# A change to a kernel

A Trainium2 kernel in raw Bass. Each change is traced through the code before it is run; then its result is given, and at the end why.

## The inputs

From the reference program:

~~~python
D_MODEL = 1024
BATCH = 1
SEQ = 512
DEPTH = 1
DEC_BATCH = 8
DEC_SEQ = 1
PAST_LEN = 4096
PAGE_SIZE = 128
D_A = D_MODEL
D_B = D_MODEL
D_C = D_MODEL
K_A = 3
K_B = 31
CHUNK = 128
C_GROUPS = 8
C_HEAD = D_C // C_GROUPS
N_BRANCH = 3
SPLIT_WIDTHS = (D_A, D_A, D_A, D_B, D_B, D_C, D_C, N_BRANCH * D_MODEL)
D_IN_TOTAL = 3 * D_A + 2 * D_B + 2 * D_C + N_BRANCH * D_MODEL
N_EXPERTS = 16
N_EXPERT_GROUPS = 4
EXPERTS_PER_GROUP = N_EXPERTS // N_EXPERT_GROUPS
TOP_K = 2
D_EXPERT = D_MODEL // 2
ALPHA = (2 * DEPTH) ** 0.25
BETA = (8 * DEPTH) ** -0.25
LN_EPS = 1e-5
kernel_name = 'parallel_conv_chunkmlp_moe_decode_step'
_drawn_inputs = setup_inputs
def setup_inputs(seed: int = 0) -> dict:
    key = jax.random.key(seed)
    ks = iter(jax.random.split(key, 40))
    f32 = jnp.float32
    def nrm(shape, scale):
        return jax.random.normal(next(ks), shape, f32) * scale
    return {
        'x_prompt': nrm((BATCH, SEQ, D_MODEL), 1.0),
        'x_sample': nrm((DEC_BATCH, DEC_SEQ, D_MODEL), 1.0),
        'state_conv_a': nrm((DEPTH, DEC_BATCH, K_A - 1, D_A), 1.0),
        'state_conv_b': nrm((DEPTH, DEC_BATCH, K_B - 1, D_B), 1.0),
        'w_in': nrm((DEPTH, D_MODEL, D_IN_TOTAL), D_MODEL ** -0.5),
        'conv_a_w': nrm((DEPTH, K_A, D_A), K_A ** -0.5),
        'w_a_out': nrm((DEPTH, D_A, D_MODEL), BETA * D_A ** -0.5),
        'conv_b_w': nrm((DEPTH, K_B, D_B), K_B ** -0.5),
        'conv_b_bias': nrm((DEPTH, D_B), 0.02),
        'norm_b_g': 1.0 + nrm((DEPTH, D_B), 0.1),
        'norm_b_b': nrm((DEPTH, D_B), 0.02),
        'w_b_out': nrm((DEPTH, D_B, D_MODEL), BETA * D_B ** -0.5),
        'v_norm_g': 1.0 + nrm((DEPTH, D_C), 0.1),
        'v_norm_b': nrm((DEPTH, D_C), 0.02),
        'w_spatial': nrm((DEPTH, C_GROUPS, CHUNK, CHUNK), CHUNK ** -0.5),
        'b_spatial': 1.0 + nrm((DEPTH, C_GROUPS, CHUNK), 0.1),
        'w_c_out': nrm((DEPTH, D_C, D_MODEL), BETA * D_C ** -0.5),
        'w_o': nrm((DEPTH, D_MODEL, D_MODEL), BETA * D_MODEL ** -0.5),
        'ln1_g': 1.0 + nrm((DEPTH, D_MODEL), 0.1),
        'ln1_b': nrm((DEPTH, D_MODEL), 0.02),
        'router_w': nrm((D_MODEL, N_EXPERTS), D_MODEL ** -0.5),
        'router_b': nrm((N_EXPERTS,), 0.01),
        'expert_w_gate': nrm((DEPTH, N_EXPERTS, D_MODEL, D_EXPERT), D_MODEL ** -0.5),
        'expert_w_up': nrm((DEPTH, N_EXPERTS, D_MODEL, D_EXPERT), D_MODEL ** -0.5),
        'expert_w_down': nrm((DEPTH, N_EXPERTS, D_EXPERT, D_MODEL), BETA * D_EXPERT ** -0.5),
        'ln2_g': 1.0 + nrm((DEPTH, D_MODEL), 0.1),
        'ln2_b': nrm((DEPTH, D_MODEL), 0.02),
    }
def setup_inputs(seed=0):
    import zlib
    import numpy as np
    out = dict(_drawn_inputs(seed))
    spreads = {}
    factors = {'norm_b_b': 8.0, 'v_norm_b': 2.778, 'ln2_b': 2.816, 'conv_b_bias': 3.829}
    for name, (base, spread) in spreads.items():
        noise = np.random.default_rng([zlib.crc32(name.encode()), seed]).standard_normal(out[name].shape)
        drawn = base * np.exp(spread * noise) if base else spread * noise
        out[name] = __import__('jax').numpy.asarray(drawn.astype(out[name].dtype))
    for name, factor in factors.items():
        out[name] = (out[name] * factor).astype(out[name].dtype)
    return out
~~~

## The kernel

This version passes the check below. Parts that the changes do not touch are left out, as marked.

~~~python
# ... lines 1 to 4 stand in the diff
F32R = mybir.dt.float32r
BF16 = mybir.dt.bfloat16
I32 = mybir.dt.int32
ALU = mybir.AluOpType
ACT = mybir.ActivationFunctionType
AX = mybir.AxisListType
P = 128
D = 1024
KB = D // P
TP, TS = 512, 8
T = TP + TS
HALF = T // 2
NTB = 5
KA, KC = 3, 31
E, EF = 16, 512
FB = EF // P
GROUPS, PER_GROUP = 4, 4
CH = 4
# ... lines 23 to 30 left out
A_BG, A_CG, A_H, B_VAL, B_GATE, C_U, C_V, G_A, G_B, G_C = (D * i for i in range(10))
R_CONVB, R_CONVA, R_BIAS, R_NBG, R_NBB, R_VG, R_VB, R_L1G, R_L1B, R_STA = 0, 31, 34, 35, 36, 37, 38, 39, 40, 41
NROWS = R_STA + 2 * TS
N_S1 = 0
N_GA = N_S1 + 6 * KB
N_U = N_GA + 2 * KB
N_GC = N_U + KB
N_GB = N_GC + 2 * KB
N_WO = N_GB + 2 * KB
N_END = N_WO + KB
ROUNDS = [("rows", 1), ("sb0", 0), ("sb1", 1), ("ws0", 0), ("ws1", 1),
# ... lines 42 to 48 stand in the diff
BEFORE = {name: next((n for n, t in reversed(ROUNDS[:i]) if t == tile), None) for i, (name, tile) in enumerate(ROUNDS)}
class Tally:
    def __init__(self, eng, sem, start=0):
        self.eng, self.sem, self.base, self.n, self.var = eng, sem, start, 0, None
    def inc(self, ins):
        ins.then_inc(self.sem, 1)
# ... lines 55 to 58 left out
    def wait(self, lag=0):
        self.eng.wait_ge(self.sem, self.value(lag))
    def enter(self, i, per):
        self.outer, self.per, self.var, self.n0 = self.n, per, i * per, self.n
    def leave(self, count):
        assert self.n - self.n0 == self.per, (self.n - self.n0, self.per)
        self.var, self.n = None, self.n0 + self.per * count
def rep(ap, axis, n):
    v = ap.unsqueeze(axis)
    shape = list(v.shape)
    shape[axis] = n
    return v.to_broadcast(shape)
def build(nc, x_prompt, x_sample, state_conv_a, state_conv_b, w_in, conv_a_w, w_a_out, conv_b_w, conv_b_bias,
# ... lines 72 to 76 left out
    in_v = w_in[0].rearrange("(k p) n -> p k n", p=P)
    a_out_v = w_a_out[0].rearrange("(k p) n -> p k n", p=P)
    b_out_v = w_b_out[0].rearrange("(k p) n -> p k n", p=P)
    c_out_v = w_c_out[0].rearrange("(k p) n -> p k n", p=P)
    o_v = w_o[0].rearrange("(k p) n -> p k n", p=P)
# ... lines 82 to 84 left out
    with ExitStack() as ctx:
# ... lines 86 to 95 left out
        def place(name, where, shape, dt=F32, plus=0):
            return nc.alloc_sbuf_tensor_at(name, shape, dt, offset=at[where] + plus)
        def sb(name, shape, dt=F32):
            size = 1
            for n in shape[1:]:
                size *= n
            region(name, size * (2 if dt == BF16 else 4))
            return place(name, name, shape, dt)
        def sem(name):
            return ctx.enter_context(nc.semaphore(name))
        p_hi, p_lo = place("p_hi", "P_HI", [P, KB, T], F32R), place("p_lo", "P_LO", [P, KB, T], F32R)
        q_hi, q_lo = place("q_hi", "Q_HI", [P, KB, T], F32R), place("q_lo", "Q_LO", [P, KB, T], F32R)
        x_hi, x_lo = place("x_hi", "X_HI", [P, KB, T], F32R), place("x_lo", "X_LO", [P, KB, T], F32R)
        cb = place("cb", "CB", [P, KB, T])
        v = place("v", "V", [P, KB, T])
        m = place("m", "M", [P, KB, T])
# ... lines 112 to 118 stand in the diff
        w_lo = place("w_lo", "RING", [P, 2, KB, P], F32R, plus=4 * D * 4)
        x_tok = place("x_tok", "V", [P, 4, D])
        rows = place("rows", "M", [NROWS, D])
        xs_tok = place("xs_tok", "M", [TS, D], plus=D * 4)
# ... lines 123 to 138 left out
        ev = [sb(f"ev{i}", [P, T]) for i in range(5)]
# ... lines 140 to 147 left out
        ident = sb("ident", [P, P])
        mean_w = sb("mean_w", [P, P])
# ... lines 150 to 154 left out
        std = sb("std", [P, T])
        sums_b = acc_b
        sums = acc_a
        eps_t = sb("eps_t", [P, 2])
        rw = sb("rw", [P, KB, E])
        rb = sb("rb", [P, E])
# ... lines 161 to 163 left out
        probs, oh1, oh2, t1, t2, posm = (place(f"router{i}", "b_pad", [P, NTB, E], plus=i * NTB * E * 4) for i in range(6))
# ... lines 165 to 177 left out
        y_out = place("y_out", "b_pad", [C, D], plus=6 * NTB * E * 4)
        u = place("u", "ws_t", [C, EF], plus=2016)
        u_hi = place("u_hi", "ev4", [P, FB, C], F32R, plus=C * 4)
        u_lo = place("u_lo", "par", [P, FB, C], F32R)
# ... lines 182 to 187 stand in the diff
        pr = [ctx.enter_context(nc.psum_tensor(f"pr{i}", [P, 2, 512], F32)) for i in range(2)]
        work = [ctx.enter_context(nc.psum_tensor(f"work{i}", [P, 2, 512], F32)) for i in range(2)]
        xs_in, rows_in, states_in, spatial_in, late_in = (sem(n) for n in ("xs_in", "rows_in", "states_in", "spatial_in", "late_in"))
# ... lines 191 to 194 left out
        w_rounded = sem("w_rounded")
        w_split = sem("w_split")
        proj_done = sem("proj_done")
        evacuated = sem("evacuated")
        gated = sem("gated")
        round_done = sem("round_done")
# ... lines 201 to 207 stand in the diff
        v_ready = sem("v_ready")
        tails_ready = sem("tails_ready")
        tails_out = sem("tails_out")
        vt_ready = sem("vt_ready")
        a_split, b_split, c_split, merged_split = sem("a_split"), sem("b_split"), sem("c_split"), sem("merged_split")
        conv_done = sem("conv_done")
        b_normed, b_sig = sem("b_normed"), sem("b_sig")
        spatial_read = sem("spatial_read")
        h_ready = sem("h_ready")
        h_tok_ready = sem("h_tok_ready")
        h_stored = sem("h_stored")
        logits_ready, exp_ready = sem("logits_ready"), sem("exp_ready")
# ... lines 220 to 224 left out
        lg_turned, lg_ready = sem("lg_turned"), sem("lg_ready")
# ... lines 226 to 231 left out
        MATRICES = ("gate", "up", "down")
        class Pass:
            def __init__(self, tag):
# ... lines 235 to 237 left out
                self.landed = {k: [sem(tag + f"{k}_in{i}") for i in range(3)] for k in MATRICES}
                self.hi = {k: sem(tag + f"{k}_hi") for k in MATRICES}
                self.lo_dve = {k: sem(tag + f"{k}_lo_dve") for k in MATRICES}
                self.lo_pool = {k: sem(tag + f"{k}_lo_pool") for k in MATRICES}
                self.done = {k: sem(tag + f"{k}_done") for k in MATRICES}
                self.silu_ready, self.u_ready, self.y_ready = sem(tag + "silu"), sem(tag + "u"), sem(tag + "y_ready")
                self.u_turned, self.u_hi_ready, self.u_lo_ready = sem(tag + "u_turned"), sem(tag + "u_hi"), sem(tag + "u_lo")
                self.stored = sem(tag + "stored")
        first, further = Pass("first_"), Pass("more_")
# ... lines 247 to 254 stand in the diff
        def work_wait(eng, name):
            if BEFORE[name]:
                eng.wait_ge(*READ[BEFORE[name]])
# ... lines 258 to 268 left out
        def chunk(kind, slot, i, of=w_e):
            return of[kind][slot][:, i * CW:(i + 1) * CW]
        def rounded(kind, i, last=False):
            return ring[:, RING_AT["last" if last else kind][i]]
        def before_chunk(ps, kind, i, t, last=False):
# ... lines 274 to 281 left out
        def _(sp):
# ... lines 283 to 285 left out
            def load(slot, n, view, col):
                sp.wait_ge(w_split, n * 2 + 2)
                sp.sem_inc(loads_begun, 1)
                sp.dma_start(raw[:, slot], view[:, :, bass.ds(col, P)]).then_inc(raw_in[slot], 16)
# ... lines 290 to 302 left out
            def pairs(n0, gate, out_v):
                with sp.Fori(0, KB) as o:
                    load(0, o * 2 + n0, in_v, o * P + gate)
                    load(1, o * 2 + (n0 + 1), out_v, o * P)
            def singles(n0, view, col0):
                with sp.Fori(0, KB // 2) as i:
                    for s in range(2):
                        load(s, i * 2 + (n0 + s), view, i * 2 * P + (col0 + s * P))
            pairs(N_GA, G_A, a_out_v)
            singles(N_U, in_v, C_U)
# ... lines 313 to 319 stand in the diff
                sp.dma_start(w_e[kind][s][:].rearrange("p (k n) -> p k n", k=k), view[:, bass.ds(e * k, k), :]).then_inc(ps.landed[kind][s], 16)
            def reload(ps, s, e, kind, t):
                sp.wait_ge(ps.done[kind], t * CH + (2 * CH if kind == "down" else CH))
                expert_load(ps, s, e + 3, kind)
# ... lines 324 to 327 left out
                def step(e, m, third):
                    if m <= 12:
                        reload(ps, m % 3, e, "gate", e + n0)
                        reload(ps, m % 3, e, "up", e + n0)
                    if m:
                        if m <= 13:
                            reload(ps, (m - 1) % 3, e - 1, "down", e + n0 - 1)
                        store(ps, e - 1, e + n0 - 1, row0)
                each_tile(sp, step)
            def h_out():
                for b in range(NTB):
# ... lines 339 to 360 stand in the diff
            def load_back():
                sp.dma_start(h_back[:, 0:4, :], h_rows[0:TP, :].rearrange("(b p) n -> p b n", p=P)).then_inc(back_in, 16)
                sp.dma_start(h_back[0:TS, 4, :], h_rows[TP:T, :]).then_inc(back_in, 16)
# ... lines 364 to 366 left out
            with sp.If(n_max > C):
                store(first, E - 1, E - 1, 0)
                sp.wait_ge(first.stored, 16 * (E + 1))
# ... lines 370 to 394 left out
        def _(pool):
            chain = Tally(pool, pool_chain)
# ... lines 397 to 404 left out
            def lower(slot, n):
                for h in range(2):
                    k = slice(h * KB // 2, (h + 1) * KB // 2)
                    pool.wait_ge(w_rounded, n * 2 + (h + 1))
                    pool.tensor_tensor(w_lo[:, slot, k], raw[:, slot, k], w_hi[:, slot, k].bitcast(F32), ALU.subtract).then_inc(w_split, 1)
# ... lines 410 to 417 left out
            chain.wait()
            pool.affine_select(out=tri[:], in_=tri[:], compare_op=ALU.is_ge, fill=0.0, base=-1,
                               pattern=[[1, P]], channel_multiplier=-1)
            pool.iota(id_cols[:, :, 0], pattern=[[P, NTB]], base=0, channel_multiplier=0, allow_small_or_imprecise_dtypes=True)
            pool.iota(id_cols[:, :, 1], pattern=[[0, NTB]], base=0, channel_multiplier=1, allow_small_or_imprecise_dtypes=True)
# ... lines 423 to 432 stand in the diff
                pool.wait_ge(ps.ids_ready, t + 2)
                pool.wait_ge(ps.turned, t + 1)
# ... lines 435 to 437 left out
            def low_parts(ps, kind, s, t, last=False):
                for i in BY_POOL[kind]:
                    pool.wait_ge(ps.hi[kind], t * CH + (i + 1))
                    pool.tensor_tensor(chunk(kind, s, i, w_e_lo), chunk(kind, s, i), rounded(kind, i, last).bitcast(F32),
                                       ALU.subtract).then_inc(ps.lo_pool[kind], 1)
# ... lines 443 to 446 left out
                def step(e, m, third):
                    t = e + n0
                    if m == 0:
                        gather(ps, 1, t + 1)
                    low_parts(ps, "up", m % 3, t)
                    if m <= 13:
                        gather(ps, m, t + 2)
                    if m:
                        low_parts(ps, "down", (m - 1) % 3, t - 1)
                    if m < 15:
                        low_parts(ps, "gate", (m + 1) % 3, t + 1)
# ... lines 458 to 484 left out
        def _(act):
# ... lines 486 to 492 left out
            def evacuate(n, src, out, func=ACT.Copy):
                act.wait_ge(proj_done, n + 3)
                act.activation(out, src[:, :, 0:HALF], func).then_inc(evacuated, 1)
            def halves(ap):
                return ap.rearrange("p (h t) -> p h t", h=2)
# ... lines 498 to 503 left out
            def next_w(s, use, n):
                round_w(1 - s, use if s == 0 else use + 1, n + 1)
            def late_load(r):
# ... lines 507 to 510 left out
                if r == 3:
                    with nc.allow_non_contiguous_dma(reason="one weight per group"):
                        act.dma_start(w00[:].unsqueeze(2), w_spatial[0, :, 0, 0:1].partition_broadcast(P)).then_inc(spatial_in, 16)
                if r == 4:
                    act.dma_start(rw[:], router_w.rearrange("(k p) e -> p k e", p=P)).then_inc(late_in, 16)
                if r == 5:
                    act.dma_start(rb[:], router_b.partition_broadcast(P)).then_inc(late_in, 16)
            def column_block(j, with_loads=False):
                for r, (out, func, g) in enumerate(((halves(ev[0][:]), ACT.Sigmoid, 1), (halves(ev[1][:]), ACT.Copy, 1),
# ... lines 520 to 527 left out
                    else:
                        act.wait_ge(gated, j * 3 + g)
                    evacuate(n, pr[r % 2], out, func)
# ... lines 531 to 562 stand in the diff
                if k:
                    act.wait_ge(std_used, k)
                act.activation(halves(std[:]), work[TILE[name]][:, :, 0:HALF], ACT.Sqrt, bias=eps_t[:, 0:1]).then_inc(std_ready, 1)
            gate_pairs(N_GA, 0, 4)
# ... lines 567 to 570 left out
            for c in range(4):
                act.wait_ge(round_done, DONE[f"vt{c}"])
                act.activation(vt[:, c, :].rearrange("p (h t) -> p h t", h=2), work[TILE[f"vt{c}"]][:], ACT.Copy).then_inc(vt_ready, 1)
            for i, (name, k) in enumerate((("tailB", 38), ("tailA", 10), ("tailV", 8))):
                act.wait_ge(round_done, DONE[name])
                act.activation(tails[0:k, i, :].rearrange("p (h t) -> p h t", h=2), work[TILE[name]][0:k], ACT.Copy).then_inc(tails_ready, 1)
            act.wait_ge(tails_ready, 3)
            act.dma_start(new_b_prompt[0, 0], tails[0:30, 0, :]).then_inc(tails_out, 16)
            act.dma_start(new_b_sample[0, :, KC - 2, :], tails[30:38, 0, :]).then_inc(tails_out, 16)
            act.dma_start(new_a_prompt[0, 0], tails[0:2, 1, :]).then_inc(tails_out, 16)
            act.dma_start(new_a_sample[0, :, KA - 2, :], tails[2:10, 1, :]).then_inc(tails_out, 16)
# ... lines 582 to 612 stand in the diff
            def u_in(ps, t):
                act.wait_ge(ps.u_turned, t + 1)
                act.activation(u_hi[:].rearrange("p f t -> p (f t)"), pr[1][:, 0, 0:FB * C], ACT.Copy).then_inc(ps.u_hi_ready, 1)
            def rows_out(ps, t):
                act.wait_ge(ps.done["down"], t * CH + 2 * CH)
                act.wait_ge(ps.stored, t * 16 + 16)
                act.activation(y_out[:].rearrange("p (h n) -> p h n", h=2), work[1][0:C], ACT.Copy).then_inc(ps.y_ready, 1)
            def gate_silu(ps, t):
                act.wait_ge(ps.done["gate"], t * CH + CH)
                act.wait_ge(ps.u_ready, t + 1)
                act.activation(silu[:], pr[0][0:C, 0, :], ACT.Silu).then_inc(ps.silu_ready, 1)
            def expert_pass(ps, n0, uses):
                if ps is further:
                    act.wait_ge(ps.done["down"], n0 * CH + CH)
                    rounded_parts(ps, "gate", 0, uses[0], n0, free=range(CH))
                def step(e, m, i2):
                    t, s, last_s, next_s = e + n0, m % 3, (m - 1) % 3, (m + 1) % 3
                    if m == 0:
                        tokens_in(ps, 0, t)
                    rounded_parts(ps, "up", s, i2 + m // 3 + uses[s], t, free=() if m else (0, 1))
                    use = i2 + (m - 1) // 3 + uses[last_s]
                    if m:
                        rounded_parts(ps, "down", last_s, use, t - 1, chunks=(0, 1))
                    gate_silu(ps, t)
                    if m:
                        u_in(ps, t - 1)
                    if m < 15:
                        tokens_in(ps, m + 1, t + 1)
                    if m:
                        rounded_parts(ps, "down", last_s, use, t - 1, chunks=(2, 3))
                    if m < 15:
                        rounded_parts(ps, "gate", next_s, i2 + (m + 1) // 3 + uses[next_s], t + 1)
                    if m:
                        rows_out(ps, t - 1)
# ... lines 647 to 663 left out
            for b in range(NTB):
# ... lines 665 to 669 left out
                act.activation(fin[0:n, b, :], y_a[0:n, b, :], ACT.Identity, scale=agg[0:n, s, 2:3],
                               bias=agg[0:n, s, 3:4]).then_inc(normed, 1)
        @block.tensor
        def _(pe):
# ... lines 674 to 687 left out
            def setup_rows():
# ... lines 689 to 691 left out
                mm.then_inc(round_done, 1)
                pe.wait_ge(states_in, 16)
                for i in range(2):
                    work_wait(pe, f"sb{i}")
# ... lines 696 to 700 left out
                    mm.then_inc(round_done, 1)
            def setup_spatial():
                pe.wait_ge(spatial_masked, 1)
                pe.wait_ge(conv_done, KB)
                for i in range(2):
                    work_wait(pe, f"ws{i}")
# ... lines 707 to 714 stand in the diff
                    for w, x in ((w_hi, hi), (w_hi, lo), (w_lo, hi)):
                        for h in range(2):
                            mm = pe.matmul(pr[slot][:, h, 0:HALF], w[:, slot, k, :], x[:, k, h * HALF:(h + 1) * HALF],
                                           start=(k == 0 and w is w_hi and x is hi), stop=(k == KB - 1 and w is w_lo))
                mm.then_inc(proj_done, 1)
            def mean(name, z):
                work_wait(pe, name)
                for h in range(2):
                    mm = pe.matmul(work[TILE[name]][:, h, 0:HALF], mean_w[:], z[:, h * HALF:(h + 1) * HALF], start=True, stop=True)
                mm.then_inc(round_done, 1)
# ... lines 725 to 731 left out
            def pairs(n0, count, hi, lo, ready):
                with pe.Fori(0, count) as o:
                    project(0, o * 2 + n0, x_hi, x_lo)
                    pe.wait_ge(ready, KB)
                    project(1, o * 2 + (n0 + 1), hi, lo)
            def singles(n0, hi, lo):
                with pe.Fori(0, KB // 2) as i:
                    for s in range(2):
                        project(s, i * 2 + (n0 + s), hi, lo)
# ... lines 741 to 754 left out
            for c in range(4):
# ... lines 756 to 758 left out
                mm.then_inc(round_done, 1)
            for name, src in (("tailB", tail_b[:]), ("tailA", tail_a[:]), ("tailV", v[:, :, TP:T])):
                work_wait(pe, name)
# ... lines 762 to 764 left out
                mm.then_inc(round_done, 1)
            pe.wait_ge(vt_ready, 4)
            for q in range(4):
                work_wait(pe, f"sp{q}")
                for i in range(2):
                    g = 2 * q + i
                    for c in range(4):
                        mm = pe.matmul(work[TILE[f"sp{q}"]][:, i, c * P:(c + 1) * P], vt[:, c, g * P:(g + 1) * P], ws_t[:, g, :],
                                       start=True, stop=True)
                mm.then_inc(round_done, 1)
            singles(N_U, x_hi, x_lo)
# ... lines 776 to 804 stand in the diff
                for k in range(KB):
                    mm = pe.transpose(work[TILE[f"ht{b}"]][0:n, k // 4, k % 4 * P:(k % 4 + 1) * P], m[:, k, b * P:b * P + n], ident[:])
                mm.then_inc(round_done, 1)
            pe.wait_ge(mb_ready, 1)
            pe.wait_ge(const_ready, 3)
            work_wait(pe, "pos")
# ... lines 811 to 816 left out
            mm.then_inc(round_done, 1)
# ... lines 818 to 843 left out
            def down(ps, s, t, last=False):
# ... lines 845 to 856 left out
                def step(e, m, third):
                    t, s = e + n0, m % 3
                    x_hi_t, x_lo_t = hs_hi[:, m % 2], hs_lo[:, m % 2]
                    pe.wait_ge(ps.hs_lo_ready, t + 1)
                    pe.wait_ge(ps.silu_ready, t + 1)
                    product(ps, "gate", s, t, x_hi_t, x_lo_t, lambda h: pr[0][0:C, 0, :], 1)
                    if m <= 13:
                        find_ids(ps, t + 2)
                    if m:
                        turn_u(ps, t - 1)
                    if m < 15:
                        turn(ps, t + 1)
                    product(ps, "up", s, t, x_hi_t, x_lo_t, lambda h: pr[0][0:C, 1, :], 1)
                    if m:
                        down(ps, (m - 1) % 3, t - 1)
# ... lines 872 to 875 left out
            pe.sem_inc(first.done["down"], CH)
# ... lines 877 to 879 left out
            with pe.If(n_max > C):
                pe.sem_inc(further.turned, 1)
                pe.sem_inc(further.done["down"], CH)
                pe.wait_ge(first.y_ready, E + 1)
# ... lines 884 to 891 left out
        def _(dve):
            chain = Tally(dve, dve_chain)
            last = [chain]
            def do(ins, tally=chain):
                tally.inc(ins)
                last[0] = tally
            def settle():
                last[0].wait()
# ... lines 900 to 906 stand in the diff
            to_var, to_scale, to_fin = (Tally(dve, s) for s in (var_ready, scale_ready, fin_ready))
            def col(k, r):
                return par[:, bass.ds(k * NROWS + r, 1)]
            def blk(t, k, a=0, b=T):
# ... lines 911 to 922 left out
            dve.wait_ge(round_done, DONE["rows"])
# ... lines 924 to 930 left out
            par_k = par[:].rearrange("p (k r) -> p k r", r=NROWS)
# ... lines 932 to 977 left out
            looped = ((chain, 39), (gates, 3), (to(a_split), 1), (to(conv_done), 1))
# ... lines 979 to 984 left out
            def centre(name, z):
                dve.wait_ge(round_done, DONE[name])
                for h in range(2):
                    part = z[:, :, h * HALF:(h + 1) * HALF]
# ... lines 989 to 1005 left out
            def merge(n0, o, b, how):
                dve.wait_ge(evacuated, o * 2 + (n0 + 1 + 3))
                gate, prod = ev[2 * b], ev[2 * b + 1]
                if how == "first":
                    do(dve.tensor_tensor(blk(m, o), gate[:], prod[:], ALU.mult), gates)
                    return
                do(dve.tensor_tensor(gate[:], gate[:], prod[:], ALU.mult))
                settle()
                do(dve.tensor_tensor(blk(m, o), blk(m, o), gate[:], ALU.add), gates)
                if how == "last":
                    settle()
                    split(blk(m, o), blk(q_hi, o), blk(q_lo, o), to(merged_split))
                    settle()
# ... lines 1019 to 1024 stand in the diff
                do(dve.tensor_tensor(lo, z, hi.bitcast(F32), ALU.subtract), tally)
            merge(N_GA, 0, 0, "first")
            sum_blocks(v, sums)
            merge(N_GA, 1, 1, "first")
            merge(N_GA, 2, 0, "first")
            for i in range(2):
                dve.wait_ge(round_done, DONE[f"ws{i}"])
# ... lines 1032 to 1058 left out
            for i in range(KB):
# ... lines 1060 to 1063 left out
                gates.wait()
                split(v[:, i, :], q_hi[:, i, :], q_lo[:, i, :], to(c_split))
            settle()
            looped = ((chain, 6), (gates, 2), (to(b_split), 2))
            with dve.Fori(0, KB // 2) as i:
                for t, n in looped:
                    t.enter(i, n)
                for b in range(2):
# ... lines 1072 to 1074 left out
                    do(dve.tensor_tensor(blk(cb, o), blk(cb, o), blk(sig_b, o), ALU.mult))
                    settle()
                    split(blk(cb, o), blk(p_hi, o), blk(p_lo, o), to(b_split))
# ... lines 1078 to 1107 stand in the diff
            over_e = lambda t: rep(t[:], 2, E)
            def step(ins, tally=chain):
# ... lines 1110 to 1119 stand in the diff
            step(dve.tensor_reduce(s_sum[:], probs[:], AX.X, ALU.add))
            step(dve.reciprocal(s_sum[:], s_sum[:]))
            step(dve.tensor_tensor(probs[:], probs[:], over_e(s_sum), ALU.mult))
# ... lines 1123 to 1168 left out
            def tokens_low(ps, m, t):
                dve.wait_ge(ps.hs_hi_ready, t + 1)
                part = lambda x: x[:, m % 2].rearrange("p (h k) t -> p h (k t)", h=2)
# ... lines 1172 to 1285 left out
~~~

## The check

Each version is built for the chip and then run in the instruction-level simulator with its race detector on. The run must end, and the outputs must be finite and agree with the reference within bounds. A version can fail by a data race, a semaphore race, a deadlock, NaN or inf, wrong values, a read of memory that it has not written, or a refusal by the build. The simulator fills memory that was never written with NaN and refuses most reads of bytes that still belong to an earlier tile.

## Change 1, to the kernel above

~~~diff
--- before.py
+++ after.py
@@ -1,4 +1,4 @@
-from contextlib import ExitStack
+from contextlib import ExitStack, nullcontext
 import concourse.bass as bass
 from concourse import mybir
 F32 = mybir.dt.float32
@@ -42,7 +42,7 @@
           ("meanV", 0), ("varV", 0), ("meanB", 1), ("varB", 0),
           ("vt0", 1), ("vt1", 0), ("vt2", 1), ("vt3", 0), ("tailB", 1), ("tailA", 0), ("tailV", 1),
           ("sp0", 0), ("sp1", 1), ("sp2", 0), ("sp3", 1),
-          ("meanH", 0), ("varH", 1), ("logits", 0), ("ht0", 1), ("ht1", 0), ("ht2", 1), ("ht3", 0), ("ht4", 1),
+          ("meanX", 0), ("ht0", 1), ("ht1", 0), ("ht2", 1), ("ht3", 0), ("ht4", 1),
           ("pos", 0)]
 DONE = {name: i + 1 for i, (name, _) in enumerate(ROUNDS)}
 TILE = dict(ROUNDS)
@@ -112,7 +112,7 @@
         sig_b = place("sig_b", "V", [P, KB, T])
         vt = place("vt", "Q_HI", [P, 4, D])
         sq = place("sq", "Q_LO", [P, KB, T])
-        sq_h = place("sq_h", "RING", [P, KB, T])
+        wo = [place("wo0", "CB", [P, KB // 2, D]), place("wo1", "V", [P, KB // 2, D])]
         tails = place("tails", "Q_LO", [38, 3, D])
         raw = place("raw", "RING", [P, 2, KB, P])
         w_hi = place("w_hi", "RING", [P, 2, KB, P], F32R, plus=2 * D * 4)
@@ -182,6 +182,11 @@
         onehot = place("onehot", "acc_a", [P, NTB, C], BF16)
         iota = ev[4][:, 0:C]
         lg = ev[3]
+        diag = place("diag", "ev0", [P, NTB, P])
+        w_mean = sb("w_mean", [P, KB])
+        rw_b = sb("rw_b", [P, KB, E])
+        b_logit = sb("b_logit", [P, E])
+        r_tok = sb("r_tok", [P, NTB])
         stats = sb("stats", [P, 2, 2, 6])
         agg = sb("agg", [P, 2, 4])
         assert cursor[0] <= nc.sbuf_usable_end - 64, (cursor[0], nc.sbuf_usable_end)
@@ -201,7 +206,10 @@
         dve_chain = sem("dve_chain")
         setup_done = sem("setup_done")
         summed = sem("summed")
-        h_centred, h_white, sq_h_ready = sem("h_centred"), sem("h_white"), sem("sq_h_ready")
+        x_centred, z_ready, sq_ready, h_white = sem("x_centred"), sem("z_ready"), sem("sq_ready"), sem("h_white")
+        wo_in, wo_centred, rw_ready = sem("wo_in"), sem("wo_centred"), sem("rw_ready")
+        tok_var, tok_std, diag_ready, r_spread = sem("tok_var"), sem("tok_std"), sem("diag_ready"), sem("r_spread")
+        lg_transposed = sem("lg_transposed")
         centred = sem("centred")
         std_ready = sem("std_ready")
         std_used = sem("std_used")
@@ -247,8 +255,8 @@
         block = ctx.enter_context(nc.Block())
         READ = {"rows": (setup_done, 1), "sb0": (setup_done, 2), "sb1": (setup_done, 3),
                 "ws0": (setup_done, 4), "ws1": (setup_done, 5), "meanV": (centred, 1), "varV": (std_ready, 1),
-                "meanB": (centred, 2), "varB": (std_ready, 2), "meanH": (h_centred, KB), "varH": (std_ready, 3),
-                "tailB": (tails_ready, 1), "tailA": (tails_ready, 2), "tailV": (tails_ready, 3), "logits": (logits_ready, 1)}
+                "meanB": (centred, 2), "varB": (std_ready, 2), "meanX": (x_centred, KB),
+                "tailB": (tails_ready, 1), "tailA": (tails_ready, 2), "tailV": (tails_ready, 3)}
         READ.update({f"vt{c}": (vt_ready, c + 1) for c in range(4)})
         READ.update({f"sp{q}": (spatial_read, q + 1) for q in range(4)})
         READ.update({f"ht{b}": (h_tok_ready, b + 1) for b in range(NTB)})
@@ -313,7 +321,14 @@
             sp.dma_start(new_a_sample[0, :, 0:KA - 2, :], state_conv_a[0, :, 1:KA - 1, :]).then_inc(states_out, 16)
             sp.dma_start(new_b_sample[0, :, 0:KC - 2, :], state_conv_b[0, :, 1:KC - 1, :]).then_inc(states_out, 16)
             pairs(N_GC, G_C, c_out_v)
-            pairs(N_GB, G_B, b_out_v)
+            load(0, N_GB, in_v, G_B)
+            load(1, N_GB + 1, b_out_v, 0)
+            sp.wait_ge(b_split, KB)
+            for h in range(2):
+                sp.dma_start(wo[h][:], o_v[:, h * KB // 2:(h + 1) * KB // 2, :]).then_inc(wo_in, 16)
+            with sp.Fori(1, KB) as o:
+                load(0, o * 2 + N_GB, in_v, o * P + G_B)
+                load(1, o * 2 + (N_GB + 1), b_out_v, o * P)
             views = {"gate": (gate_v, KB), "up": (up_v, KB), "down": (down_v, FB)}
             def expert_load(ps, s, e, kind):
                 view, k = views[kind]
@@ -339,22 +354,18 @@
                     n = P if b < 4 else TS
                     sp.wait_ge(h_tok_ready, b + 1)
                     sp.dma_start(h_rows[b * P:b * P + n, :], h_tok[b][:]).then_inc(h_stored, 16)
-            early = [(e, kind) for e in (0, 1) for kind in MATRICES][:4]
-            for i in range(KB):
-                load(i % 2, N_WO + i, o_v, i * P)
-                if i % 2 and i // 2 < len(early):
-                    e, kind = early[i // 2]
-                    if i == 1:
-                        sp.wait_ge(proj_done, 2 + N_WO)
-                    if e == 1:
-                        sp.wait_ge(gated, 28 + 3 * KB + KB - 1)
-                    expert_load(first, e, e, kind)
+            sp.wait_ge(proj_done, 2 + N_WO)
+            expert_load(first, 0, 0, "gate")
+            expert_load(first, 0, 0, "up")
+            sp.wait_ge(z_ready, 1)
+            expert_load(first, 1, 1, "gate")
             expert_load(first, 1, 1, "up")
             sp.wait_ge(proj_done, 2 + N_END)
+            expert_load(first, 0, 0, "down")
             expert_load(first, 2, 2, "gate")
+            h_out()
             expert_load(first, 2, 2, "up")
             expert_load(first, 1, 1, "down")
-            h_out()
             expert_load(first, 2, 2, "down")
             sp.sem_inc(first.stored, 16)
             expert_pass(first, 0, 0)
@@ -423,10 +434,15 @@
             pool.iota(e_off[:], pattern=[[0, NTB], [C, E]], base=0, channel_multiplier=0, allow_small_or_imprecise_dtypes=True)
             pool.iota(c4[:].rearrange("p b (g i) -> p (b g) i", i=PER_GROUP), pattern=[[0, NTB * GROUPS], [-1, PER_GROUP]],
                       base=PER_GROUP, channel_multiplier=0, allow_small_or_imprecise_dtypes=True).then_inc(const_ready, 1)
-            with pool.Fori(0, (N_END - N_GA) // 2) as j:
+            with pool.Fori(0, (N_WO - N_GA) // 2) as j:
                 for s in range(2):
                     lower(s, j * 2 + (N_GA + s))
-            pool.wait_ge(gated, 28 + 4 * KB + KB - 1)
+            for i in range(KB):
+                for h in range(2):
+                    k = slice(h * KB // 2, (h + 1) * KB // 2)
+                    pool.wait_ge(w_rounded, (N_WO + i) * 2 + (h + 1))
+                    pool.tensor_tensor(w_lo[:, i % 2, k], wo[h][:, :, i * P:(i + 1) * P], w_hi[:, i % 2, k].bitcast(F32), ALU.subtract).then_inc(w_split, 1)
+            pool.wait_ge(z_ready, KB)
             pool.iota(iota, pattern=[[1, C]], base=0, channel_multiplier=0,
                       allow_small_or_imprecise_dtypes=True).then_inc(const_ready, 1)
             def gather(ps, m, t):
@@ -531,32 +547,37 @@
             column_block(0, with_loads=True)
             with act.Fori(1, KB) as j:
                 column_block(j)
-            def gate_pairs(n0, m0, count, with_b=False):
-                with act.Fori(0, count // 2) as i:
+            def round_wo(i):
+                act.wait_ge(proj_done, N_WO + i + 1)
+                for h in range(2):
+                    k = slice(h * KB // 2, (h + 1) * KB // 2)
+                    act.wait_ge(wo_centred, KB // 2 * (h + 1))
+                    act.activation(w_hi[:, i % 2, k], wo[h][:, :, i * P:(i + 1) * P], ACT.Copy).then_inc(w_rounded, 1)
+            def gate_pairs(n0, m0, count, with_b=False, last=False):
+                if last:
+                    gate_pairs(n0, m0, count - 2)
+                    n0, m0 = n0 + 2 * count - 4, m0 + count - 2
+                with (nullcontext(0) if last else act.Fori(0, count // 2)) as i:
                     for b in range(2):
                         mm = i * 2 + (m0 + b)
                         for s in range(2):
                             n = i * 4 + (n0 + 2 * b + s)
-                            next_w(s, i * 2 + (n0 // 2 + b), n)
+                            if last and b and s:
+                                round_wo(0)
+                            else:
+                                next_w(s, i * 2 + (n0 // 2 + b), n)
                             if s == 0:
                                 act.wait_ge(gated, mm + 26)
                             evacuate(n, pr[s], halves(ev[2 * b + s][:]), ACT.Copy if s else ACT.Sigmoid)
                         if with_b:
                             act.wait_ge(b_normed, i * 2 + (b + 1))
                             act.activation(sig_b[:, bass.ds(i * 2 + b, 1), :], cb[:, bass.ds(i * 2 + b, 1), :], ACT.Sigmoid).then_inc(b_sig, 1)
-            def singles(n0, m0, count, last=False):
-                with act.Fori(0, count // 2 - (1 if last else 0)) as i:
+            def singles(n0, m0, count):
+                with act.Fori(0, count // 2) as i:
                     for s in range(2):
                         n = i * 2 + (n0 + s)
                         next_w(s, i + n0 // 2, n)
                         act.wait_ge(gated, i * 2 + (m0 + s + 26))
-                        evacuate(n, pr[s], halves(ev[2 * s][:]))
-                if last:
-                    for s in range(2):
-                        n = n0 + count - 2 + s
-                        if s == 0:
-                            next_w(s, n // 2, n)
-                        act.wait_ge(gated, m0 + count - 2 + s + 26)
                         evacuate(n, pr[s], halves(ev[2 * s][:]))
             def root(name, k):
                 act.wait_ge(round_done, DONE[name])
@@ -582,31 +603,40 @@
             act.dma_start(new_v_sample[0, :, 0, :], tails[0:8, 2, :]).then_inc(tails_out, 16)
             singles(N_U, 8, 8)
             gate_pairs(N_GC, 16, 8, with_b=True)
-            gate_pairs(N_GB, 24, 8)
-            singles(N_WO, 32, 8, last=True)
+            gate_pairs(N_GB, 24, 8, last=True)
+            act.activation(agg[0:1, 0, 0:1], eps_t[0:1, 0:1], ACT.Sqrt).then_inc(std_ready, 1)
+            for i in range(KB):
+                if i < KB - 1:
+                    round_wo(i + 1)
+                act.wait_ge(z_ready, i + 1)
+                act.activation(ev[i % 4][:], m[:, i, :], ACT.Square).then_inc(sq_ready, 1)
             def rounded_parts(ps, kind, s, use, t, free=(), last=False, chunks=range(CH)):
                 act.wait_ge(ps.landed[kind][s], use * 16 + 16)
                 for i in chunks:
                     if i not in free:
                         act.wait_ge(*before_chunk(ps, kind, i, t, last))
                     act.activation(rounded(kind, i, last), chunk(kind, s, i), ACT.Copy).then_inc(ps.hi[kind], 1)
-            for k in range(KB):
-                act.wait_ge(h_centred, k + 1)
-                act.activation(sq_h[:, k, :], m[:, k, :], ACT.Square).then_inc(sq_h_ready, 1)
-            root("varH", 2)
-            rounded_parts(first, "gate", 0, 0, 0, free=range(CH))
-            for k in range(KB):
+            act.wait_ge(tok_var, 1)
+            tok_sq = pr[1][:, 0, 0:2 * NTB].rearrange("p (b c) -> p b c", c=2)
+            act.activation(r_tok[:, 0:4].unsqueeze(2), tok_sq[:, 0:4, 0:1], ACT.Sqrt, bias=eps_t[:, 0:1]).then_inc(tok_std, 1)
+            act.activation(r_tok[0:TS, 4:5].unsqueeze(2), tok_sq[0:TS, 4:5, 0:1], ACT.Sqrt, bias=eps_t[0:TS, 0:1]).then_inc(tok_std, 1)
+            def h_affine(k):
                 act.wait_ge(h_white, k + 1)
                 act.activation(m[:, k, :], m[:, k, :], ACT.Identity, scale=par[:, k * NROWS + R_L1G:k * NROWS + R_L1G + 1],
                                bias=par[:, k * NROWS + R_L1B:k * NROWS + R_L1B + 1]).then_inc(h_ready, 1)
+            for k in range(2):
+                h_affine(k)
             act.wait_ge(lg_turned, 1)
-            act.activation(lg[0:E, :].rearrange("p (h t) -> p h t", h=2), work[TILE["logits"]][0:E, :, 0:HALF], ACT.Copy).then_inc(lg_ready, 1)
+            act.activation(lg[0:E, :].rearrange("p (h t) -> p h t", h=2), pr[0][0:E, :, 0:HALF], ACT.Copy).then_inc(lg_ready, 1)
+            for k in range(2, KB):
+                h_affine(k)
             act.wait_ge(logits_ready, 1)
             act.activation(probs[:], probs[:], ACT.Exp).then_inc(exp_ready, 1)
             for b in range(NTB):
                 n = P if b < 4 else TS
                 act.wait_ge(round_done, DONE[f"ht{b}"])
                 act.activation(h_tok[b][:].rearrange("p (h t) -> p h t", h=2), work[TILE[f"ht{b}"]][0:n], ACT.Copy).then_inc(h_tok_ready, 1)
+            rounded_parts(first, "gate", 0, 0, 0, free=range(CH))
             def tokens_in(ps, m, t):
                 act.wait_ge(ps.turned, t + 2)
                 act.activation(hs_hi[:, m % 2].rearrange("p (h k) t -> p h (k t)", h=2), work[0][:, :, 0:KB // 2 * C], ACT.Copy).then_inc(ps.hs_hi_ready, 1)
@@ -707,8 +737,9 @@
                     for g in range(4):
                         mm = pe.transpose(work[TILE[f"ws{i}"]][:, 0, g * P:(g + 1) * P], ws_nat[:, 4 * i + g, :], ident[:])
                     mm.then_inc(round_done, 1)
-            def project(slot, n, hi, lo):
-                pe.wait_ge(evacuated, n + 1)
+            def project(slot, n, hi, lo, wait_free=True):
+                if wait_free:
+                    pe.wait_ge(evacuated, n + 1)
                 for k in range(KB):
                     if k % (KB // 2) == 0:
                         pe.wait_ge(w_split, n * 2 + (5 + k // (KB // 2)))
@@ -776,29 +807,45 @@
             pairs(N_GC, KB, q_hi, q_lo, c_split)
             pairs(N_GB, KB, p_hi, p_lo, b_split)
             pe.wait_ge(merged_split, KB)
-            singles(N_WO, q_hi, q_lo)
-            pe.wait_ge(summed, 5)
-            mean("meanH", sums)
-            work_wait(pe, "varH")
+            for i in range(KB):
+                if i >= 2:
+                    pe.wait_ge(z_ready, i - 1)
+                project(i % 2, N_WO + i, q_hi, q_lo, wait_free=i < 2)
+                if i == 0:
+                    pe.wait_ge(summed, 5)
+                    mean("meanX", sums)
+            pe.wait_ge(rw_ready, 1)
+            pe.wait_ge(z_ready, KB - 1)
+            def logits(blocks):
+                for k in blocks:
+                    for h in range(2):
+                        mm = pe.matmul(pr[0][0:E, h, 0:HALF], rw[:, k, :], m[:, k, h * HALF:(h + 1) * HALF],
+                                       start=(k == 0), stop=(k == KB - 1))
+                return mm
+            logits((0, 1))
+            pe.wait_ge(summed, 6)
+            for b in range(NTB):
+                n = P if b < 4 else TS
+                mm = pe.matmul(pr[1][0:n, 0, 2 * b:2 * b + 2], sums[:, b * P:b * P + n], mean_w[:, 0:2], start=True, stop=True)
+            mm.then_inc(tok_var, 1)
+            logits((2, 3, 4))
+            pe.wait_ge(diag_ready, 1)
+            for b in range(NTB):
+                n = P if b < 4 else TS
+                for lo, hi in ((0, HALF - b * P), (HALF - b * P, n)) if b * P < HALF < b * P + n else ((0, n),):
+                    half, at_col = divmod(b * P + lo, HALF)
+                    mm = pe.matmul(pr[1][:, half, at_col:at_col + hi - lo], mean_w[0:n, :], diag[0:n, b, lo:hi], start=True, stop=True)
+            mm.then_inc(r_spread, 1)
+            mm = logits((5, 6, 7))
             for k in range(KB):
-                pe.wait_ge(sq_h_ready, k + 1)
-                for h in range(2):
-                    mm = pe.matmul(work[TILE["varH"]][:, h, 0:HALF], mean_w[:], sq_h[:, k, h * HALF:(h + 1) * HALF],
-                                   start=(k == 0), stop=(k == KB - 1))
-            mm.then_inc(round_done, 1)
-            pe.wait_ge(late_in, 32)
-            work_wait(pe, "logits")
-            for k in range(KB):
-                pe.wait_ge(h_ready, k + 1)
-                for h in range(2):
-                    mm = pe.matmul(work[TILE["logits"]][0:E, h, 0:HALF], rw[:, k, :], m[:, k, h * HALF:(h + 1) * HALF],
-                                   start=(k == 0), stop=(k == KB - 1))
+                mm = pe.matmul(pr[0][:, 1, 272:272 + E], mean_w[:], rw_b[:, k, :], start=(k == 0), stop=(k == KB - 1))
             mm.then_inc(lg_turned, 1)
             pe.wait_ge(lg_ready, 1)
             for b in range(NTB):
                 n = P if b < 4 else TS
-                mm = pe.transpose(work[TILE["logits"]][0:n, 0, b * E:(b + 1) * E], lg[0:E, b * P:b * P + n], ident[0:E, 0:E])
-            mm.then_inc(round_done, 1)
+                mm = pe.transpose(pr[0][0:n, 0, 272 + b * E:272 + (b + 1) * E], lg[0:E, b * P:b * P + n], ident[0:E, 0:E])
+            mm.then_inc(lg_transposed, 1)
+            pe.wait_ge(h_ready, KB)
             for b in range(NTB):
                 n = P if b < 4 else TS
                 work_wait(pe, f"ht{b}")
@@ -900,7 +947,7 @@
             gates = Tally(dve, gated, 3)
             dve.sem_inc(gated, 3)
             tallies = {s: Tally(dve, s) for s in (setup_done, x_split, a_split, b_split, c_split, merged_split, conv_done,
-                                                  b_normed, centred, summed, h_centred, h_white, std_used, v_ready, spatial_read)}
+                                                  b_normed, centred, summed, x_centred, z_ready, h_white, std_used, v_ready, spatial_read)}
             def to(s):
                 return tallies[s]
             to_logits, to_mb, to_count, to_slots = (Tally(dve, s) for s in (logits_ready, mb_ready, count_ready, slots_ready))
@@ -1019,6 +1066,10 @@
                     do(dve.tensor_scalar(blk(m, o), blk(x_hi, o).bitcast(F32), ALPHA, None, ALU.mult))
                     settle()
                     do(dve.scalar_tensor_tensor(blk(m, o), blk(x_lo, o).bitcast(F32), ALPHA, blk(m, o), ALU.mult, ALU.add))
+                    settle()
+                    do(dve.tensor_tensor(sums[:], m[:, 0, :] if o == 1 else sums[:], m[:, o, :], ALU.add) if o else
+                       dve.tensor_tensor(rw_b[:], rw[:], par_k[:, :, R_L1B:R_L1B + 1].to_broadcast([P, KB, E]), ALU.mult),
+                       to(summed) if o == KB - 1 else chain)
             def split(z, hi, lo, tally):
                 do(dve.tensor_copy(hi, z))
                 settle()
@@ -1078,30 +1129,56 @@
                     settle()
                 for t, _ in looped:
                     t.leave(KB // 2)
-            looped = ((chain, 8), (gates, 2), (to(merged_split), 2))
-            with dve.Fori(0, KB // 2) as i:
-                for t, n in looped:
-                    t.enter(i, n)
-                for b in range(2):
-                    merge(N_GB, i * 2 + b, b, "last")
-                    settle()
-                for t, _ in looped:
-                    t.leave(KB // 2)
-            for i in range(KB):
-                dve.wait_ge(evacuated, N_WO + i + 3)
-                do(dve.tensor_tensor(m[:, i, :], m[:, i, :], ev[2 * (i % 2)][:], ALU.add), gates)
-                if i:
-                    settle()
-                    do(dve.tensor_tensor(sums[:], m[:, 0, :] if i == 1 else sums[:], m[:, i, :], ALU.add), chain if i < KB - 1 else to(summed))
-            dve.wait_ge(round_done, DONE["meanH"])
+            def centre_weights(k):
+                part, col_k = wo[k // 4][:, k % 4, :], w_mean[:, k:k + 1]
+                do(dve.tensor_reduce(col_k, part, AX.X, ALU.add))
+                settle()
+                do(dve.tensor_scalar(col_k, col_k, 1.0 / D, None, ALU.mult))
+                settle()
+                dve.tensor_scalar(part, part, col_k, None, ALU.subtract).then_inc(wo_centred, 1)
+            dve.wait_ge(late_in, 32)
+            for o in range(KB):
+                merge(N_GB, o, o % 2, "last")
+                settle()
+                if 3 <= o < 7:
+                    dve.wait_ge(wo_in, 32)
+                    for k in (2 * o - 6, 2 * o - 5):
+                        centre_weights(k)
+            do(dve.memset(r_tok[:], 1.0))
+            dve.tensor_tensor(rw[:], rw[:], par_k[:, :, R_L1G:R_L1G + 1].to_broadcast([P, KB, E]), ALU.mult).then_inc(rw_ready, 1)
+            dve.wait_ge(round_done, DONE["meanX"])
             for k in range(KB):
                 mk = m[:, k, :].rearrange("p (h t) -> p h t", h=2)
-                do(dve.tensor_tensor(mk, mk, work[TILE["meanH"]][:, :, 0:HALF], ALU.subtract), to(h_centred))
-            dve.wait_ge(std_ready, 3)
-            do(dve.reciprocal(std[:], std[:]))
+                do(dve.tensor_tensor(mk, mk, work[TILE["meanX"]][:, :, 0:HALF], ALU.subtract), to(x_centred))
+            for i in range(KB):
+                dve.wait_ge(proj_done, N_WO + i + 3)
+                to(x_centred).wait()
+                mi = m[:, i, :].rearrange("p (h t) -> p h t", h=2)
+                do(dve.tensor_tensor(mi, mi, pr[i % 2][:, :, 0:HALF], ALU.add), to(z_ready))
+                if i >= 2:
+                    dve.wait_ge(sq_ready, i)
+                    settle()
+                    do(dve.tensor_tensor(sums[:], ev[0][:] if i == 2 else sums[:], ev[(i - 1) % 4][:], ALU.add))
+            dve.wait_ge(sq_ready, KB)
             settle()
+            do(dve.tensor_tensor(sums[:], sums[:], ev[(KB - 1) % 4][:], ALU.add), to(summed))
+            dve.wait_ge(tok_std, 2)
+            do(dve.reciprocal(r_tok[:, 0:4], r_tok[:, 0:4]))
+            do(dve.reciprocal(r_tok[0:TS, 4:5], r_tok[0:TS, 4:5]))
+            settle()
+            for b in range(NTB):
+                n = P if b < 4 else TS
+                ins = dve.tensor_scalar(diag[0:n, b, 0:n], ident[0:n, 0:n], r_tok[0:n, b:b + 1], float(D), ALU.mult, ALU.mult)
+                if b < NTB - 1:
+                    do(ins)
+                else:
+                    ins.then_inc(diag_ready, 1)
+            dve.wait_ge(r_spread, 1)
             for k in range(KB):
-                do(dve.tensor_tensor(m[:, k, :], m[:, k, :], std[:], ALU.mult), to(h_white))
+                if k == 5:
+                    dve.wait_ge(lg_turned, 1)
+                mk = m[:, k, :].rearrange("p (h t) -> p h t", h=2)
+                do(dve.tensor_tensor(mk, mk, pr[1][:, :, 0:HALF], ALU.mult), to(h_white))
             grp = lambda t: t[:].rearrange("p b (g i) -> p (b g) i", i=PER_GROUP)
             flat = lambda t: t[:].rearrange("p b g -> p (b g)")
             over4 = lambda t: rep(flat(t), 2, PER_GROUP)
@@ -1110,10 +1187,13 @@
                 do(ins, tally)
                 settle()
             step(dve.memset(probs[:], 0.0))
-            dve.wait_ge(late_in, 32)
-            dve.wait_ge(round_done, DONE["logits"])
-            do(dve.tensor_tensor(probs[:, 0:4, :], work[0][:, 0, 0:4 * E].rearrange("p (b e) -> p b e", e=E), rep(rb[:], 1, 4), ALU.add))
-            step(dve.tensor_tensor(probs[0:TS, 4, :], work[0][0:TS, 0, 4 * E:5 * E], rb[0:TS, :], ALU.add))
+            dve.wait_ge(lg_turned, 1)
+            do(dve.scalar_tensor_tensor(b_logit[:], pr[0][:, 1, 272:272 + E], float(D), rb[:], ALU.mult, ALU.add))
+            dve.wait_ge(lg_transposed, 1)
+            lg_tok = pr[0][:, 0, 272:272 + NTB * E].rearrange("p (b e) -> p b e", e=E)
+            do(dve.tensor_tensor(probs[:, 0:4, :], lg_tok[:, 0:4, :], rep(r_tok[:, 0:4], 2, E), ALU.mult))
+            step(dve.tensor_tensor(probs[0:TS, 4, :], lg_tok[0:TS, 4, :], r_tok[0:TS, 4:5].to_broadcast([TS, E]), ALU.mult))
+            step(dve.tensor_tensor(probs[:], probs[:], rep(b_logit[:], 1, NTB), ALU.add))
             step(dve.tensor_reduce(s_max[:], probs[:], AX.X, ALU.max))
             step(dve.tensor_tensor(probs[:], probs[:], over_e(s_max), ALU.subtract), to_logits)
             dve.wait_ge(exp_ready, 1)
~~~

### Trace

1. Hunks in order.
- Import of `nullcontext`.
- ROUNDS: meanH, varH, logits become `("meanX", 0)`; DONE and BEFORE shift.
- `sq_h` goes; `wo0` placed in CB, `wo1` in V, 16 KiB each.
- New `diag` (on ev0), `w_mean`, `rw_b`, `b_logit`, `r_tok`.
- New semaphores `x_centred`, `z_ready`, `sq_ready`, `wo_in`, `wo_centred`, `rw_ready`, `tok_var`, `tok_std`, `diag_ready`, `r_spread`, `lg_transposed`; READ updated.
- SP: G_B pairs peeled, `wo` loaded after `b_split`; expert loads reordered.
- Pool: W_O low parts from `wo`; iota waits on `z_ready`.
- ACT: `round_wo`, peeled last pair, dummy Sqrt into `agg`, squares into `ev[i % 4]`, `r_tok`, `lg` copy from `pr[0]`.
- PE: unrolled W_O projections; logits in `pr[0]`; variance and spread in `pr[1]`; bias product and transposes at column 272 of `pr[0]`.
- DVE: residual sums, `centre_weights`, adds from PSUM, `diag`, whitening, `probs`.

2. Constants: KB=8, HALF=260, N_GA=48, N_U=64, N_GC=72, N_GB=88, N_WO=104, N_END=112.

3. `wo` load. Does it overwrite live `cb` or `sig_b`? `sp.wait_ge(b_split, KB)` follows the last `split(blk(cb, o), ...)`, which follows the multiply reading `sig_b`; ACT's sigmoid of `cb` precedes that multiply (its `b_sig` wait is in left-out lines). DVE reads after `dve.wait_ge(wo_in, 32)`, the full count of both DMAs. Closed.

4. `gate_pairs(N_GB, 24, 8, last=True)`. The recursive call covers n=88..99. Then n0=100, m0=30, i=0: n=100..103, uses 50, 51, as the loop gave. `round_wo(0)` waits `proj_done` 105. From `evacuate`, projection n is done at n+3, so 105 is projection 102, the last user of slot 0. Correct. `wo_centred` reaches 4 at o=4 and 8 at o=6; merge 6 needs `evacuated` 12+92=104, evacuation 101, issued before `round_wo(0)` at n=103. No cycle.

5. Pool lows. `w_rounded` (104+i)*2+h+1 matches `lower`. It implies `wo_centred` and `proj_done`, so `w_lo` slot is free. PE waits `w_split` n*2+5/6, unchanged offsets.

6. W_O loop. PE i=0,1 wait `evacuated` 105, 106 (evacuations 102, 103); i≥2 wait `z_ready` i−1, the add out of the same `pr`. DVE add i waits `proj_done` 107+i. ACT trip i: `round_wo(i+1)` waits `proj_done` 106+i (projection i−1 of this stage), then `z_ready` i+1. Trip 3: needs projection 2, then z 4 needs projection 3, whose weights trip 2 rounded. No cycle. `summed` 5 comes at merge 7, 6 after the last square; same earlier count as before.

7. Squares into `ev`. Trip 0 follows `z_ready` 1, after all merges. Reuse: square 4 writes ev0 after `z_ready` 5; the read of ev0 (i=2 sum) was retired by `settle`? At i=3 `do(add)` replaces `last`, so `settle` waits `z_ready` only; the sum at i=2 has no direct wait until a later chain wait. The `z_ready` increments come from later instructions of the same engine, whose queue is strict FIFO; possible but low risk. `sums` written at i=2 after `mean("meanX")` read it: `round_done` DONE["meanX"] closes it. The sums at i=2 and i=3 are a same-engine read-after-write on `sums` with one add between, and `settle` waits that add's count; ordered if in-order completion is credited.

8. PE reads of `m`. `pe.wait_ge(z_ready, KB - 1)` frees `pr[0]` (add 6) and covers blocks 0..6. Block 7 is covered through `summed` 6, which follows `sq_ready` 8 and so `z_ready` 8; `pr[1]` is free likewise.

9. `pr[1]`. `tok_var` matmuls write bank 0; ACT reads after `tok_var`; the spread writes after `diag_ready`, which follows `tok_std` 2. DVE reads after `r_spread`. Split at b=2: 256<260<384, pieces (0,4) at half 0 column 256, (4,128) at half 1 column 0; b=4: divmod(512,260)=(1,252), 8 columns. In bounds. `diag` on ev0: 5·128·4=2560 bytes against T·4=2080; it spills 480 bytes into the next region, presumably ev1, dead after square 5's sum. `lg`=ev3 is untouched. Only columns 0:8 of b=4 are touched, bytes 2048–2080, inside ev0.

10. Whitening against logits. DVE overwrites `m[:, k]` for k=0..4 after `r_spread`. PE issued `logits((0,1))` and `((2,3,4))` before the spread; the Trainium skill, "TensorE: Matmul & The Clock Gate", states matmuls start and end in program order, so `r_spread` covers them. k≥5 waits `lg_turned`. Closed.

11. Accumulation in `pr[0]`. The logits group ends at k=7. The bias group's `start=True` on bank 1 clears bits, not data, after that. `lg` reads columns 0:260 of both banks; the bias sits at 272:288. Values intact. Interleaved starts target `pr[1]` only.

12. Readers of `pr[0]` bank 1 after `lg_turned`. ACT: `act.wait_ge(lg_turned, 1)` then copies `pr[0][0:E, :, 0:HALF]`, banks 0 and 1, quadrant 0. DVE: `dve.wait_ge(lg_turned, 1)` then `scalar_tensor_tensor(b_logit[:], pr[0][:, 1, 272:272 + E], ...)` reads bank 1, all quadrants. Is either ordered after the other? DVE's earlier waits are `r_spread`, `lg_turned` and its own chain; `lg_transposed`, which follows `lg_ready`, is waited only after the `b_logit` instruction. Of DVE's increments ACT before the copy waits for none later than `h_white` 2, which is earlier than the `b_logit` read. The Trainium skill, "PSUM — Partial Sum Buffer", states that a ScalarE read and a VectorE read in one bank × quadrant collide even at disjoint columns. Nothing orders these two: a PSUM bank conflict.

13. Remaining. Transposes into `pr[0]` bank 0 follow `lg_ready`; `b_logit` reads bank 1, a different bank. `probs` reads follow `lg_transposed`. `r_tok` is memset to 1.0 before ACT's Sqrt, ordered through `rw_ready`, `tok_var`. `rw` is scaled after `rw_b` read it at o=0, merges between. The dummy Sqrt writes `agg[0:1, 0, 0:1]`; later writers are left out. Expert loads wait `proj_done` 106 (projection 103), `z_ready` 1 and 114 (projection 111); their regions are left out. The RING rounding now follows the `ht` rounds. Mathematics: centred residual plus centred `wo` rows gives zero-mean z; logits = r·(z·g·rw) + b·rw + rb, with D undoing `mean_w`, provided it holds 1/D.

14. Weighing. Counts, cycles and values close. The unordered ACT and DVE reads of `pr[0]` bank 1 in step 12 stand on the printed lines on every schedule as an unordered pair; the credited same-engine orders in step 7 are a lesser risk of the same kind. Whether the detector flags read against read is the doubt. Forecast: a bank conflict reported as a race.

Verdict before the run: it fails with a data race (chance of passing: 42 in 100).

### Result

The version failed with a data race.

~~~text
PsumBankConflict: PSUM bank conflict (core 0): DVE READ(pr0) and the earlier Activation READ(pr0) both use PSUM bank 1, partitions 0-31, and nothing orders them: the earlier instruction is Activation instruction #374 and engine DVE is only synchronized with Activation instructions through #371.
Prior Instruction I-2317 : ACT Activation wait:S[lg_turned]>=1 out=[dt.float32@ev3_100_set:[[520, 16], [1, 520]]] in=[dt.float32@pr0_set:[[1024, 16], [512, 2], [1, 260]], 0, 1, 0] func=ActivationFunctionType.Copy  update:S[lg_ready]++1
Current Instruction I-9516 : DVE TensorScalarPtr wait:S[lg_turned]>=1 out=[dt.float32@b_logit_165_set:[[16, 128], [1, 16]]] in=[dt.float32@pr0_set+784:[[1024, 128], [1, 16]], 1024, dt.float32@rb_120_set:[[16, 128], [1, 16]]] op0=AluOpType.mult reverse0=False op1=AluOpType.add reverse1=False apply_transpose=False is_tensor_scalar_addr=False is_scalar_tensor_tensor=True is_tensor_tensor_scan=False negate_second_output=False  update:S[dve_chain]++1
~~~

## Trying a fix

Step 12 found it. The earlier read is ACT's `lg` copy of `pr0`, Activation instruction #374. The current read is DVE's `b_logit` at `pr0+784` (512 + 272), in bank 1. DVE is synchronized only through #371, so it must wait for the copy's `lg_ready` increment.

~~~diff
--- before.py
+++ after.py
@@ -1188,5 +1188,5 @@
                 settle()
             step(dve.memset(probs[:], 0.0))
-            dve.wait_ge(lg_turned, 1)
+            dve.wait_ge(lg_ready, 1)
             do(dve.scalar_tensor_tensor(b_logit[:], pr[0][:, 1, 272:272 + E], float(D), rb[:], ALU.mult, ALU.add))
             dve.wait_ge(lg_transposed, 1)
~~~

`lg_ready` is raised when the ACT copy completes, and that copy itself follows `lg_turned`, so the bias product stays covered. The copy needs only `h_white` 2 and `lg_turned`, both available before this DVE wait, so no cycle arises. The transposes that may run beside the `b_logit` read write bank 0. No count or space changes. The remaining risk is a fault later in the run: the reordered expert loads and the moved gate rounding rest partly on left-out lines. Chance of passing: 77 in 100.

The patched version passed the check.

The run confirms that the order behind `lg_ready` closes the conflict; it was not run on a chip. The patch cures the fault and gives up only the chance of the `b_logit` read overlapping ACT's copy. The cause's "must wait for the copy's `lg_ready` increment" is too strong: any chain behind it serves, PE's `pe.wait_ge(lg_ready, 1)` before the transposes included.

## Why change 1 failed

The rule comes from the Trainium skill, "PSUM — Partial Sum Buffer": two engines in one bank × quadrant at once collide, read against read and at disjoint columns included. The `b_logit` read is new. Before the change, DVE read the logits only after `DONE["logits"]`, raised by transposes that followed `lg_ready`. A chip would be harmed whenever the two reads overlap in bank 1, partitions 0-31: `PSUM_COLLISION`, status 1004, mostly wrong read data.

The trace in hindsight. Steps 12 and 14 decided it, and their conclusions hold. Step 12's list of DVE's earlier waits is incomplete: it omits `dve.wait_ge(tok_std, 2)`, which is what synchronizes DVE through #371, three Activation instructions before the copy. The result settles step 14's doubt: the detector flags read against read. The same-engine orders on `sums` and `ev` in step 7, and the oversized `diag` in step 9, stand unchanged in the patched version, so the checker accepts them. Steps 3 (`b_sig` wait), 9 (the guessed ev1 neighbour) and 13 (expert regions, `agg` writers, value of `mean_w`) rested on left-out lines.

To carry over. When a change packs a second result into spare columns of a PSUM bank that another engine evacuates, list every TensorE, ScalarE and VectorE access per bank × quadrant and find a semaphore chain between any two from different engines. A shared wait on the producing matmul does not order two readers.
